# A change to a kernel

A Trainium2 kernel in raw Bass. Each change is traced through the code before it is run; then its result is given, and at the end why.

## The inputs

From the reference program:

~~~python
D_MODEL = 2048
BATCH = 1
SEQ = 256
DEPTH = 1
CHUNK = 64
PLE_DIM = 256
EPS = 1e-6
ATT_HEAD_DIM = 64
ATT_WIDTH = D_MODEL // 2
ATT_HEADS = ATT_WIDTH // ATT_HEAD_DIM
BAND_CHUNKS = 9
MAX_REL_DIST = 256
GLA_HEADS = 4
GLA_WIDTH = D_MODEL // 2
GLA_DV = GLA_WIDTH // GLA_HEADS
GLA_KEY_WIDTH = GLA_WIDTH // 2
GLA_DK = GLA_KEY_WIDTH // GLA_HEADS
GLA_GATE_RANK = 16
GLA_GATE_TAU = 16.0
MIX_WIDTH = ATT_WIDTH + GLA_WIDTH
IN_SPLITS = (ATT_WIDTH, ATT_WIDTH, ATT_WIDTH,
             GLA_KEY_WIDTH, GLA_KEY_WIDTH,
             GLA_WIDTH, GLA_WIDTH,
             GLA_GATE_RANK)
IN_PROJ_WIDTH = sum(IN_SPLITS)
D_FF = 5632
CONV_WIDTH = 3
HEAD_DIM = 64
A_Q_HEADS = 16
A_KV_HEADS = 4
A_GROUP = A_Q_HEADS // A_KV_HEADS
WINDOW = 128
B_HEADS = 16
BLOCK = 128
D_FF_2 = ((8 * D_MODEL // 3 + 255) // 256) * 256
A_Q_W = A_Q_HEADS * HEAD_DIM
A_KV_W = A_KV_HEADS * HEAD_DIM
B_W = B_HEADS * HEAD_DIM
IN_WIDTH = sum(IN_SPLITS_2)
_drawn_inputs = setup_inputs
def setup_inputs(seed=0):
    out = dict(first_inputs(seed))
    for name, value in second_inputs(seed + 1).items():
        if name != "x":
            out[name + "_2"] = value
    return out
def setup_inputs(seed=0):
    import zlib
    import numpy as np
    out = dict(_drawn_inputs(seed))
    spreads = {}
    factors = {'b_ffn_conv': 3.537,
     'norm_ple_w': 6.219,
     'norm_mix_g_2': 5.25,
     'sink_logits_2': 34.841,
     'norm_ffn_g_2': 4.071,
     'norm_final_g_2': 7.633}
    for name, (base, spread) in spreads.items():
        noise = np.random.default_rng([zlib.crc32(name.encode()), seed]).standard_normal(out[name].shape)
        drawn = base * np.exp(spread * noise) if base else spread * noise
        out[name] = __import__('jax').numpy.asarray(drawn.astype(out[name].dtype))
    for name, factor in factors.items():
        out[name] = (out[name] * factor).astype(out[name].dtype)
    return out
~~~

## The kernel

This version passes the check below. Parts that the changes do not touch are left out, as marked.

~~~python
from contextlib import ExitStack
import concourse.bass as bass
from concourse import mybir
F32 = mybir.dt.float32
F32R = mybir.dt.float32r
ACT = mybir.ActivationFunctionType
ALU = mybir.AluOpType
AXX = mybir.AxisListType.X
P = 128
T = 256
TB = T // P
D = 2048
KT = D // P
NT = 512
# ... lines 15 to 22 left out
GLA_HEADS = 4
GLA_DK = 128
GLA_DV = 256
GLA_KW = GLA_HEADS * GLA_DK
GLA_W = GLA_HEADS * GLA_DV
# ... lines 28 to 37 left out
FKT = FF // P
# ... lines 39 to 44 left out
C_IN1 = 0
C_OUT1 = C_IN1 + GATE1 // NT * 8
C_UP1 = C_OUT1 + D // NT * 8
C_DOWN1 = C_UP1 + 2 * FF // NT * 8
C_PROJ = C_DOWN1 + D // NT * FKT // 2
C_PLE = C_PROJ + D // NT
C_IN2 = C_PLE + D // NT * 8
C_BR = C_IN2 + 8704 // NT * 8
# ... lines 53 to 76 left out
N_IN1, N_F1, N_PLE, N_END1, N_IN2, N_F2, N_END2 = range(7)
# ... lines 78 to 82 left out
STATE_SLOT, ATTN_SLOT, OUT_SLOT, ROOT_SLOT = 33, 37, 41, 45
# ... lines 84 to 94 left out
def landed(n):
    return sum(2 if m < C_OUT1 and (m - C_IN1) // 8 in QK_TILES else 1 for m in range(n % RING, n + 1, RING))
# ... lines 97 to 108 left out
def two_blocks_kernel(nc, x, p, norm_mix_w, w_in, rel_bias, w_gate_up, b_gate, gla_norm_w, w_out, norm_ffn_w,
# ... lines 110 to 112 left out
    with ctx:
        def sem(name):
            return ctx.enter_context(nc.semaphore(name))
# ... lines 116 to 166 left out
        EN = sb("EN", [P, GLA_HEADS, T], at=o1)
        AT = sb("AT", [P, TB * GLA_HEADS, P], at=o1 + 4096)
        BIAS = sb("BIAS", [P, HEADS, 3 * P], at=o1 + 8192)
        o2 = o1 + 32768
        EB = sb("EB", [P, GLA_HEADS, T], at=o2)
        KE = sb("KE", [P, TB, GLA_KW], at=o2 + 4096)
        QD = sb("QD", [P, GLA_HEADS, T], at=o2 + 8192)
        KI = sb("KI", [P, GLA_HEADS, T], at=o2 + 12288)
        ST = sb("ST", [P, 3, GLA_HEADS, GLA_DV], at=o2 + 16384)
# ... lines 176 to 178 left out
        osq = sb("osq", [P, TB, GLA_HEADS], at=o2 + 31744)
        osm = sb("osm", [P, TB, GLA_HEADS], at=o2 + 31808)
        osr = sb("osr", [P, TB, GLA_HEADS], at=o2 + 31872)
        oiv = sb("oiv", [P, TB, GLA_HEADS], at=o2 + 31936)
        gnw = sb("gnw", [P, GLA_DV // P], at=o2 + 32000)
# ... lines 184 to 207 left out
        norm_rows = sb("norm_rows", [6 * KT + GLA_DV // P, P], at=base)
        conv_rows = sb("conv_rows", [2 * FKT, 4, P], at=base + 512)
        PP = sb("PP", [P, TB, D], at=base)
# ... lines 211 to 238 left out
        acc = ctx.enter_context(nc.psum_tensor("acc", [P, 2, TB, NT], F32))
        tp = ctx.enter_context(nc.psum_tensor("tp", [P, 4, NT], F32))
        def acc_bank(n):
            return acc[:, n // 2, n % 2, :]
        w_loaded = [sem(f"w_loaded{s}") for s in range(RING)]
        hi_done, lo_done, chunk_used = sem("hi_done"), sem("lo_done"), sem("chunk_used")
        acc_free = [sem("acc_free0"), sem("acc_free1")]
# ... lines 246 to 281 left out
        def slices_of(count):
            return lambda n: (acc_free[n % 2], pair(count, n % 2) + n // 2 + 1)
# ... lines 284 to 290 left out
        def evacuated(n):
            return acc_free[n % 2], A_IN1 + n // 2 + 1
# ... lines 293 to 303 left out
        def _(sp):
# ... lines 305 to 326 left out
            for n in range(KT // CHUNK_KT):
                cols = slice(n * T, (n + 1) * T)
                sp.dma_start(X[:, :, cols], x[:, cols].rearrange("(a p) n -> p a n", p=P)).then_inc(x_in[n], 16)
                load(w_in, CHUNK_KT * n, slice(QG1, QG1 + NT), C_IN1, n)
            def queries_and_keys(n, i):
                for q in range(KT // CHUNK_KT):
                    j = C_IN1 + 8 * n + q
# ... lines 334 to 339 left out
            for n in range(1, GATE1 // NT):
                if n in QK_TILES:
                    queries_and_keys(n, QK_TILES.index(n))
                else:
                    col = (VA1 + V_TILES.index(n) * NT if n in V_TILES else
                           RG1 + R_TILES.index(n) * NT if n in R_TILES else QG1 + n * NT)
                    tile(w_in, col, KT, C_IN1 + 8 * n, 0)
# ... lines 347 to 356 left out
            for n in range(D // NT):
                load(w_ple_proj, 0, bass.ds(n * NT, NT), C_PROJ, n)
            plain(w_ple_gate, C_PLE, 0, D // NT)
            plain(w_in2, C_IN2, 0, 8704 // NT)
# ... lines 361 to 376 left out
        def _(pool):
# ... lines 378 to 404 left out
            pool.wait_ge(chunk_used, 3)
# ... lines 406 to 409 left out
            pool.wait_ge(chunk_used, 20)
# ... lines 411 to 415 left out
            pool.memset(AT[:], 0.0).then_inc(at_zero, 1)
            pool.wait_ge(at_copied, 1)
            pool.affine_select(out=AT[:], in_=AT[:], compare_op=ALU.is_ge, fill=0.0, base=0,
                               pattern=[[0, TB * GLA_HEADS], [1, P]], channel_multiplier=-1).then_inc(at_masked, 1)
            pool.wait_ge(inv_row_done, 1)
            for n in range(4 * (FF // NT)):
                pool.wait_ge(acc_free[n % 2], A_UP1 + n // 2 + 1)
# ... lines 423 to 425 left out
            pool.wait_ge(chunk_used, C_PROJ)
# ... lines 427 to 436 left out
            pool.wait_ge(acc_free[0], A_IN2 + 2)
# ... lines 438 to 444 left out
        def _(pe):
            def chunk(H, L, kt, base, j, a, first, last, it=None, per=0, into=acc):
                n = base + j
                pe.wait_ge(lo_done, (n if it is None else n + per * it) + 1)
                for k in range(CHUNK_KT):
                    for tb in range(TB):
                        cols = slice(tb * P, (tb + 1) * P)
                        o, s = into[:, a, tb, :] if into is acc else into[:, tb, :], n % RING
# ... lines 453 to 456 left out
                mm.then_inc(chunk_used, 1)
            def tile(H, L, nk, base, j0, a, count, it=None, per=0, each=1, kt0=0, between=None, groups=None, into=acc):
                if into is acc:
                    pe.wait_ge(acc_free[a], count if it is None else count + each * it)
# ... lines 461 to 512 left out
                        o = tp[:, banks(p)[h % 2], a:a + c]
                        mm = pe.matmul(o, Q[half(h), p, a:b], K[half(h), k_at(h), 0:c], start=True, stop=True)
                        if a:
                            mm.then_inc(s_full, 1)
            def turn_weights(p, g, B, extra=0):
                pe.wait_ge(p_scaled, 2 * g + 2)
                for h in range(2):
                    for b in range(3):
                        col = b * P + (extra if b else 0)
                        mm = pe.transpose(tp[:, banks(p)[h], b * P:(b + 1) * P], B[:, h, col:col + P], ident[:])
                    mm.then_inc(pt_full, 1)
            def weigh(p, B, v_of):
                o = tp[:, banks(p)[0], :]
                for kb in range(TB):
                    for h in range(2):
                        mm = pe.matmul(o[half(h), kb * P:T], v_of(2 * p + h, kb), B[:, h, kb * T:kb * T + T - kb * P],
                                       start=(kb == 0), stop=(kb == 1), skip_group_check=True)
                mm.then_inc(o_full, 1)
            pe.wait_ge(masks, 1)
# ... lines 532 to 538 stand in the diff
                pe.wait_ge(vec_ready, 1)
                rows_in = 6 * KT + GLA_DV // P
                pe.transpose(acc_bank(3)[:, 0:rows_in], norm_rows[:], ident[0:rows_in, 0:rows_in])
                for n in range(4):
                    mm = pe.transpose(acc_bank(2)[:, n * 2 * FKT:(n + 1) * 2 * FKT], conv_rows[:, n, :],
                                      ident[0:2 * FKT, 0:2 * FKT])
                mm.then_inc(vec_turned, 1)
            def x_landed(g):
                return x_in[g], 16
            def turn_next(q):
                turn_convs(q)
                if q < 6:
                    turn(x_cols, G_X1, [2 + q], x_landed, True)
            turn(x_cols, G_X1, range(2), x_landed, True)
            tile(AH, AL, KT, C_IN1, 0, 0, A_IN1, groups=G_X1, between=turn_next)
            def turn_four(m, block_of, bank):
                for b in range(4):
                    mm = pe.transpose(tp[:, bank, b * P:(b + 1) * P], block_of(b // TB, b % TB), ident[:])
                mm.then_inc(qk_turned, 1)
# ... lines 558 to 569 left out
            def gla_slot(s):
# ... lines 571 to 584 left out
                elif s == DECAY_SLOT + 1:
                    for tb in range(TB):
                        for h in range(GLA_HEADS):
# ... lines 588 to 590 left out
                elif GTURN_SLOT <= s < GTURN_SLOT + GLA_HEADS:
# ... lines 592 to 601 left out
                elif s in (STATE_SLOT, STATE_SLOT + 1):
                    if s == STATE_SLOT:
                        pe.wait_ge(ke_done, 1)
                        pe.wait_ge(qk_decayed, 2 * GLA_HEADS)
                        pe.wait_ge(*evacuated(3))
                    for h in range(2 * (s - STATE_SLOT), 2 * (s - STATE_SLOT) + 2):
                        for c in range(2):
                            rows_c = slice(c * LOOK, (c + 1) * LOOK)
                            mm = pe.matmul(tp[:, 2 * c + h // 2, (h % 2) * GLA_DV:(h % 2 + 1) * GLA_DV],
                                           KE[rows_c, 0, h * P:(h + 1) * P],
                                           P1[rows_c, 0, VG_COL + h * GLA_DV:VG_COL + (h + 1) * GLA_DV],
                                           start=True, stop=True)
                    mm.then_inc(upd_full, 1)
                elif s == STATE_SLOT + 3:
                    pe.wait_ge(state_done, GLA_HEADS)
                    for h in range(GLA_HEADS):
                        mm = pe.matmul(tp[:, h // 2, (h % 2) * GLA_DV:(h % 2 + 1) * GLA_DV],
                                       KE[0:LOOK, 1, h * P:(h + 1) * P],
                                       P1[0:LOOK, 1, VG_COL + h * GLA_DV:VG_COL + (h + 1) * GLA_DV],
                                       start=True, stop=True)
                    mm.then_inc(upd_full, 1)
                elif s == ATTN_SLOT:
                    pe.wait_ge(state_done, 2 * GLA_HEADS)
                    for tb in range(TB):
                        for h in range(GLA_HEADS):
                            cols = slice(tb * P, (tb + 1) * P)
                            mm = pe.matmul(tp[:, 2 + tb, h * P:(h + 1) * P], KI[:, h, cols], QD[:, h, cols],
                                           start=True, stop=True)
                    mm.then_inc(at_full, 1)
                elif OUT_SLOT <= s < OUT_SLOT + 4:
                    tb, hs = divmod(s - OUT_SLOT, 2)
# ... lines 633 to 643 stand in the diff
                                continue
                            mm = pe.matmul(o[half_ * LOOK:(half_ + 1) * LOOK, :],
                                           QD[:, h, c * LOOK:(c + 1) * LOOK], ST[:, c - 1, h, :],
                                           start=False, stop=True, skip_group_check=True)
                    mm.then_inc(og_full, 1)
            def band_slot(s):
                p = pair_at(BAND_SLOTS, s - WEIGHTS)
                if p is not None:
                    turn_weights(p, p, PB)
                p = pair_at(BAND_SLOTS, s)
                if p is not None:
                    if p >= 2:
                        pe.wait_ge(o_lo, p - 1)
                    pe.wait_ge((qk_copied, qk_copied_v)[p % 2], p // 2 + 1)
                    scores(p, p, QT1, KT1, lambda h: h // 2)
                p = pair_at(BAND_SLOTS, s - WEIGH)
                if p is not None:
                    pe.wait_ge(pt_copied, 2 * p + 2)
# ... lines 662 to 678 left out
            for n in range(1, GATE1 // NT):
                tile(AH, AL, KT, C_IN1 + 8 * n, 0, n % 2, A_IN1 + n // 2,
# ... lines 681 to 684 left out
            def narrow_tile(j0, a, count, it=None, between=None):
                pe.wait_ge(acc_free[a], count if it is None else count + 2 * it)
                for q in range(4):
# ... lines 688 to 691 left out
                    for k in range(4):
                        kt = 4 * q + k
                        for f in range(2):
                            o, cols = acc[:, a, f, :], slice(f * P, (f + 1) * P)
# ... lines 696 to 700 left out
                    mm.then_inc(chunk_used, 1)
# ... lines 702 to 738 left out
            for n in range(D // NT):
                tile(PTH, PTL, CHUNK_KT, C_PROJ, n, n % 2, A_PROJ + n // 2, groups=G_P)
            four_tiles(x_cols, G_PLE, AH, AL, C_PLE, A_PLE, slices_of(A_DOWN1), ahead=True,
                       after=turn_ahead(x_cols, G_X2, slices_scaled(X_PLE), 3))
            turned_tile(x_cols, G_X2, XH, XL, KT, C_IN2, 0, A_IN2, slices_scaled(X_PLE), ahead=True)
            tile(XH, XL, KT, C_IN2, 8, 1, A_IN2)
            tile(XH, XL, KT, C_IN2, 16, 0, A_IN2 + 1)
# ... lines 746 to 820 left out
            for n in range(W_TILE, S_TILE):
                tile(XH, XL, KT, C_IN2, 8 * n, n % 2, A_IN2 + n // 2,
                     between=lambda q: window_slot(8 * (n - W_TILE) + q))
            for n in range(S_TILE, IN2_TILES):
                tile(XH, XL, KT, C_IN2, 8 * n, n % 2, A_IN2 + n // 2,
# ... lines 826 to 842 left out
            def turn_h(it, first):
                def go(q):
                    if q != 1:
                        return
                    pe.wait_ge(acc_free[1], A_UP2[1] + it + 1)
# ... lines 848 to 872 left out
        def _(act):
            def hi(base, js, it=None, per=0):
                for j in js:
                    n = base + j
                    if n >= C_END:
                        continue
                    at = n if it is None else n + per * it
                    act.wait_ge(w_loaded[n % RING], 16 * landed(n) if it is None
                                else 16 * landed(n) + 16 * (per // RING) * it)
                    if it is not None or n >= RING:
                        act.wait_ge(chunk_used, at - RING + 1)
                    act.activation(WH[:, n % RING], WR[:, n % RING], ACT.Copy).then_inc(hi_done, 1)
            def turn(H, group, gs, w=None):
                for g in gs:
                    n = group + g
                    act.wait_ge(turned, n + 1)
                    if w is None:
                        last = act.activation(H[:, 2 * g:2 * g + 2, :].rearrange("p a t -> p (a t)"), tp[:, n % 4, :],
                                              ACT.Copy)
                    else:
                        for k in range(2):
                            last = act.activation(H[:, 2 * g + k, :], tp[:, n % 4, k * T:(k + 1) * T], ACT.Copy,
                                                  scale=gain(w, 2 * g + k))
                    last.then_inc(turned_hi, 1)
            def squares(ready, norm, slices=range(4)):
                for n in slices:
                    act.wait_ge(*ready(n))
                    if norm and n == 0:
                        act.wait_ge(sums, norm)
                    for tb in range(TB):
                        k = 8 * norm + 2 * n + tb
# ... lines 904 to 907 left out
            def sqrt_of(norm):
                act.wait_ge(mean, norm + 1)
                act.activation(sroot[:], smean[:], ACT.Sqrt).then_inc(root, 1)
            def hi_and_turn(base, j0, H, group, gs, w=None):
                for g in gs:
                    hi(base, [j0 + g - gs[0]])
                    turn(H, group, [g], w)
            def start(base, H, group, w, ready, norm, done=0):
                for n in range(4):
                    hi_and_turn(base, 4 + n, H, group, [4 + n], w)
                    if n >= done:
                        squares(ready, norm, [n])
                if done:
                    hi(base, [8])
                sqrt_of(norm)
            def plain(base, n_it, per=16):
                with act.Fori(0, n_it) as i:
                    hi(base, range(4, 4 + per), i, per)
            act.preload_act_table_set("sqrt_and_others")
            act.wait_ge(vec_ready, 1)
            for n in range(4):
                turn(AH, G_X1, [n], 0)
                hi(C_IN1, [n])
            for n in range(4):
# ... lines 932 to 939 stand in the diff
                if n >= 2:
                    act.wait_ge(pt_full, n - 1)
                act.activation(B[:, n % 2, 0:mid], S[:, n % 2, 0:mid], ACT.Exp, bias=M[:, h, 0:1],
                               accum_out=R[:, h, 0:1])
                act.activation(B[:, n % 2, mid:3 * P + 2 * extra], S[:, n % 2, mid:3 * P + 2 * extra], ACT.Exp,
                               bias=M[:, h, 1:2], accum_out=R[:, h, 1:2]).then_inc(e_done, 1)
            def copy_weights(p, g, B):
                for h in range(2):
                    act.wait_ge(pt_full, 2 * g + h + 1)
                    if g:
                        act.wait_ge(o_full, g)
                    act.activation(B[:, h, :], tp[:, banks(p)[h], 0:3 * P], ACT.Copy).then_inc(pt_copied, 1)
            def out_hi(H, kt, p, g):
                act.wait_ge(o_full, g + 1)
                act.activation(H[:, kt, :], tp[:, banks(p)[0], 0:T], ACT.Copy).then_inc(o_hi, 1)
            def copy_pair(Q, K, m, p, bank):
                if m % 2 == 0:
                    act.wait_ge(qk_turned, m + 1)
                    act.activation(Q[:, p, :], tp[:, bank, 0:T], ACT.Copy, scale=HD ** -0.5)
                    act.activation(K[:, p, :], tp[:, bank, T:2 * T], ACT.Copy).then_inc(qk_copied, 1)
            def gla_slot(s):
                if s == GATE_SLOT - 3:
                    act.wait_ge(masks, 6)
                    act.activation(ident_r[:], ident[:], ACT.Copy)
                    act.activation(mask_r[:], neg_mask[:], ACT.Copy).then_inc(masks_r, 1)
                elif s == GATE_SLOT - 2:
                    act.wait_ge(gate_in, 16)
                    act.wait_ge(gate_pad, 1)
                    act.activation(WGH, WG[:], ACT.Copy).then_inc(gate_hi, 1)
# ... lines 969 to 989 left out
                elif s == ATTN_SLOT:
                    act.wait_ge(at_full, 1)
                    act.wait_ge(at_zero, 1)
                    for half_ in range(2):
                        part = slice(half_ * LOOK, (half_ + 1) * LOOK)
                        for tb in range(TB):
                            last = act.activation(AT[part, tb * GLA_HEADS:(tb + 1) * GLA_HEADS, part],
                                                  tp[part, 2 + tb, :].rearrange("p (h t) -> p h t", h=GLA_HEADS)[:, :, part],
                                                  ACT.Copy)
                    last.then_inc(at_copied, 1)
                elif OUT_SLOT <= s < OUT_SLOT + 4:
                    tb, hs = divmod(s - OUT_SLOT, 2)
                    act.wait_ge(og_full, s - OUT_SLOT + 1)
                    for h in range(2 * hs, 2 * hs + 2):
                        k = tb * GLA_HEADS + h
                        if k:
                            act.wait_ge(og_squared, k)
                        act.activation(junk[:, 0:GLA_DV], tp[:, 2 * tb + hs, (h % 2) * GLA_DV:(h % 2 + 1) * GLA_DV],
                                       ACT.Square, accum_out=osq[:, tb, h:h + 1]).then_inc(og_squared, 1)
                    if k == 2 * GLA_HEADS - 1:
                        act.wait_ge(og_mean, 1)
                        act.activation(osr[:], osm[:], ACT.Sqrt).then_inc(og_root, 1)
                elif s in (ROOT_SLOT, ROOT_SLOT + 1):
                    hs = s - ROOT_SLOT
                    act.wait_ge(og_inv, 1)
                    for h in range(2 * hs, 2 * hs + 2):
                        last = act.activation(P1[:, 1, VG_COL + h * GLA_DV:VG_COL + (h + 1) * GLA_DV],
                                              tp[:, 2 + hs, (h % 2) * GLA_DV:(h % 2 + 1) * GLA_DV], ACT.Copy,
                                              scale=oiv[:, 1, h:h + 1])
                    last.then_inc(og_read_a, 1)
            def silu(n):
                act.wait_ge(chunk_used, C_IN1 + 8 * (n + 1))
                for tb in range(TB):
                    last = act.activation(P1[:, tb, (n - R_TILES[0]) * NT:(n - R_TILES[0] + 1) * NT], acc[:, n % 2, tb, :],
                                          ACT.Silu, scale=inv[:, N_IN1, tb:tb + 1])
                last.then_inc(acc_free[n % 2], 1)
# ... lines 1026 to 1041 left out
            act.wait_ge(inv_ready, N_IN1 + 1)
            for s in range(8, GATE1 // NT * 8):
                hi(C_IN1, [s + 4])
# ... lines 1045 to 1050 left out
            hi(C_OUT1, range(8, 18))
            for n in range(2):
                squares(slices_of(A_OUT1), N_F1, [n])
                hi(C_OUT1, range(18 + 6 * n, 24 + 6 * n))
# ... lines 1055 to 1057 left out
            hi(C_UP1, [4])
            turn(AH, G_F1, [6, 7], 1)
            squares(slices_of(A_OUT1), N_F1, [3])
            hi(C_UP1, [5])
            sqrt_of(N_F1)
            hi(C_UP1, range(6, 8))
            def evac_low(a, half, it):
                act.wait_ge(chunk_used, C_UP1 + 8 * half + 4 * a + 4 + 16 * it)
                act.activation(U[:, a], acc[:, a, :, T:2 * T], ACT.Copy).then_inc(u_low, 1)
            evac_low(0, 0, 0)
            hi(C_UP1, range(8, 10))
            act.wait_ge(inv_row_full, 1)
            act.activation(inv_row[:, 0, :], tp[:, 0, 0:T], ACT.Copy, scale=-1.0).then_inc(inv_row_done, 1)
# ... lines 1071 to 1079 left out
            def up1(it, split, done=0):
                for half in range(2):
# ... lines 1082 to 1084 left out
                    split(range(j + (0 if half else done), j + 2))
                    start_conv(0, half, it)
                    split([j + 2])
                    act.wait_ge(conv_done, 4 * it + 2 * half + 1)
                    act.activation(CV[:, 0], CV[:, 0], ACT.Gelu_apprx_tanh).then_inc(gelu_done, 1)
                    split([j + 3])
                    evac_low(1, half, it)
                    split(range(j + 4, j + 6))
                    start_conv(1, half, it)
                    split([j + 6])
                    act.wait_ge(h_ready, 2 * it + half + 1)
                    act.activation(BH[:, bass.ds(it * 4 + 2 * half, 2), :], CV[:, 0], ACT.Copy).then_inc(h_hi, 1)
                    split([j + 7])
            up1(0, lambda js: hi(C_UP1, js), 2)
            with act.Fori(1, FF // NT) as i:
                up1(i, lambda js: hi(C_UP1, js, i, 16))
            plain(C_DOWN1 + 4, 18, 4)
            hi(C_DOWN1, [80])
            turn(PTH, G_P, [0])
# ... lines 1104 to 1110 stand in the diff
                act.wait_ge(chunk_used, C_PLE + 8 * (a + 1) + 16 * it)
                if not first:
                    act.wait_ge(x_scaled, X_PLE + 2 * it + a)
                for tb in range(TB):
                    last = act.activation(GT[:, tb, :], acc[:, a, tb, :], ACT.Sigmoid, scale=inv[:, N_PLE, tb:tb + 1])
                last.then_inc(acc_free[a], 1)
            for n in range(D // NT - 1):
                hi(C_PLE + 8 * n, range(8 if n == 0 else 4, 12))
                gate(n % 2, n // 2, first=(n == 0))
            for n in range(3):
                hi(C_PLE, [28 + n])
                if n < 2:
                    squares(slices_scaled(X_PLE), N_END1, [n])
            hi_and_turn(C_PLE, 31, XH, G_X2, range(4), 3)
            gate(1, 1)
            hi(C_PLE, [35])
            start(C_IN2, XH, G_X2, 3, slices_scaled(X_PLE), N_END1, done=2)
            hi(C_IN2, [9])
            for n in range(4):
                hi(C_IN2, [10 + n])
                squares(slices_scaled(X_NORM), N_IN2, [n])
            sqrt_of(N_IN2)
            hi(C_IN2, range(14, 28))
            act.preload_act_table_set("natural_log_exp_and_others")
            def copy_window(q):
                m = PAIRS + q
                if q in (0, 2):
                    act.wait_ge(qk_turned, m + 1)
                    act.activation(QT2[:, 2 * q:2 * q + 2, :].rearrange("p a t -> p (a t)"), tp[:, q, :], ACT.Copy,
                                   scale=HD ** -0.5).then_inc(qk_copied, 1)
                elif q == 4:
                    act.wait_ge(qk_turned, m + 1)
                    act.activation(KT2[:, 0:2, :].rearrange("p a t -> p (a t)"), tp[:, q - 4, :],
                                   ACT.Copy).then_inc(qk_copied, 1)
            for s in range(8 * (S_TILE - W_TILE)):
                hi(C_IN2, [28 + s])
# ... lines 1147 to 1163 left out
            def gates(n):
                a = (S_TILE + n) % 2
                act.wait_ge(chunk_used, C_IN2 + 8 * (S_TILE + n + 1))
                if n == 4:
                    act.wait_ge(o_full, 2 * PAIRS)
                for tb in range(TB):
                    last = act.activation(PG[:, tb, n * NT:(n + 1) * NT], acc[:, a, tb, :], ACT.Sigmoid,
                                          scale=inv[:, N_IN2, tb:tb + 1])
                last.then_inc(acc_free[a], 1)
                if 8 * n < STICK_SLOTS[-1] + WEIGHTS:
                    act.preload_act_table_set("natural_log_exp_and_others")
            for s in range(8 * (IN2_TILES - S_TILE)):
                hi(C_IN2, [8 * S_TILE + 4 + s])
# ... lines 1177 to 1195 left out
            hi(C_BR, range(4, 12))
            with act.Fori(1, D // NT - 1) as i:
                hi(C_BR, range(4, 12), i, 8)
            hi(C_BR, range(28, 32))
            hi_and_turn(C_BR, 32, MH, G_M2, range(4))
            hi_and_turn(C_OUT2, 4, MH, G_M2, range(4, 8))
            hi(C_OUT2, range(8, 30))
            hi_and_turn(C_OUT2, 30, AH, G_F2, range(4), 4)
            hi(C_OUT2, range(34, 36))
            start(C_UP2, AH, G_F2, 4, slices_of(A_OUT2), N_F2)
            def up2(it, split):
                split(range(8, 12))
                act.wait_ge(inv_ready, N_F2 + 1)
                act.wait_ge(chunk_used, C_UP2 + 8 + 16 * it)
                for tb in range(TB):
                    s = act.activation(SG[:, tb, :], acc[:, 0, tb, :], ACT.Silu, scale=inv[:, N_F2, tb:tb + 1])
                s.then_inc(acc_free[0], 1)
                split(range(12, 20))
                split(range(20, 22))
                for b in range(2):
                    act.wait_ge(hb_turned, 2 * it + b + 1)
                    act.activation(BH[:, bass.ds(it * 4 + 2 * b, 2), :].rearrange("p a t -> p (a t)"), tp[:, b, :],
                                   ACT.Copy).then_inc(hb_hi, 1)
                split(range(22, 24))
            with act.Fori(0, FF // NT) as i:
                up2(i, lambda js: hi(C_UP2, js, i, 16))
            act.preload_act_table_set("sqrt_and_others")
            hi(C_DOWN2, range(8, 4 + FKT // 2))
            for n in range(1, D // NT):
                hi(C_DOWN2 + n * (FKT // 2), range(4, 8))
                squares(slices_of(A_DOWN2), N_END2, [n - 1])
                hi(C_DOWN2 + n * (FKT // 2), range(8, 4 + FKT // 2))
# ... lines 1228 to 1233 left out
            for n in range(2):
                for tb in range(TB):
                    xs = X[:, tb, n * NT:(n + 1) * NT]
                    last = act.activation(xs, xs, ACT.Copy, scale=inv[:, N_END2, tb:tb + 1])
                last.then_inc(scaled_act, 1)
        @block.vector
        def _(dve):
            def lo(base, js, it=None, per=0):
                for j in js:
                    n = base + j
                    if n >= C_END:
                        continue
                    at = n if it is None else n + per * it
                    dve.wait_ge(hi_done, at + 1)
                    dve.tensor_tensor(WL[:, n % RING], WR[:, n % RING], WH[:, n % RING].bitcast(F32),
                                      ALU.subtract).then_inc(lo_done, 1)
# ... lines 1250 to 1263 left out
            def norm(n):
                dve.wait_ge(squared, 8 * (n + 1))
                dve.tensor_reduce(ssum[:], ss[:], AXX, ALU.add).then_inc(sums, 1)
                dve.wait_ge(sums, n + 1)
                dve.tensor_scalar(smean[:], ssum[:], 1.0 / D, EPS, ALU.mult, ALU.add).then_inc(mean, 1)
                dve.wait_ge(root, n + 1)
                dve.reciprocal(inv[:, n, :], sroot[:]).then_inc(inv_ready, 1)
                dve.wait_ge(inv_ready, n + 1)
            def scaled(dst, a, base, it, n):
                dve.wait_ge(chunk_used, base + 8 * (a + 1) + 16 * it)
                for tb in range(TB):
                    last = dve.tensor_scalar(dst(tb), acc[:, a, tb, :], inv[:, n, tb:tb + 1], None, ALU.mult)
                last.then_inc(acc_free[a], 1)
            def residual(n, a, end, it=0, per=0):
                dve.wait_ge(chunk_used, end + per * it)
                for tb in range(TB):
                    xs = X[:, tb, bass.ds(n * NT, NT)]
                    last = dve.tensor_tensor(xs, acc[:, a, tb, :], xs, ALU.add)
                last.then_inc(acc_free[a], 1)
            def lo_and_turn(base, j0, H, L, group, gs, w=None):
                for g in gs:
                    lo(base, [j0 + g - gs[0]])
                    turn(H, L, group, [g], w)
            def residuals(base, per, last, first=4):
                for n in range(D // NT):
                    if n < D // NT - 1:
                        lo(base + n * per, range(4 if n else first, 4 + per))
                    else:
                        last()
                    residual(n, n % 2, base + (n + 1) * per)
            dve.memset(smean[:], 0.0).then_inc(acc_free[0], 1)
            dve.memset(WGS[:, KT * 2 * RANK:].bitcast(F32), 0.0).then_inc(gate_pad, 1)
            dve.wait_ge(vec_turned, 1)
            dve.tensor_copy(vec[:, 0:KT], acc_bank(3)[:, 0:KT]).then_inc(vec_ready, 1)
# ... lines 1298 to 1311 stand in the diff
            def copy_pair(Q, K, m, p, bank):
                if m % 2:
                    dve.wait_ge(qk_turned, m + 1)
                    dve.tensor_scalar(Q[:, p, :], tp[:, bank, 0:T], HD ** -0.5, None, ALU.mult)
                    dve.tensor_copy(K[:, p, :], tp[:, bank, T:2 * T]).then_inc(qk_copied_v, 1)
            def normalise(n, h, B, R, C, extra=0):
                mid = P + extra
                dve.wait_ge(e_done, n + 1)
                dve.reciprocal(C[:, h, :], R[:, h, :]).then_inc(rec_done, 1)
                dve.wait_ge(rec_done, n + 1)
                dve.tensor_scalar(B[:, n % 2, 0:P], B[:, n % 2, 0:P], C[:, h, 0:1], None, ALU.mult)
                dve.tensor_scalar(B[:, n % 2, mid:mid + T], B[:, n % 2, mid:mid + T], C[:, h, 1:2], None,
                                  ALU.mult).then_inc(p_scaled, 1)
            def out_lo(H, L, kt, p, g):
                dve.wait_ge(o_hi, g + 1)
                dve.tensor_tensor(L[:, kt, :], tp[:, banks(p)[0], 0:T], H[:, kt, :].bitcast(F32),
                                  ALU.subtract).then_inc(o_lo, 1)
            def state(c, h, bank):
                upd = tp[:, bank, (h % 2) * GLA_DV:(h % 2 + 1) * GLA_DV]
# ... lines 1331 to 1336 left out
            def gla_slot(s):
# ... lines 1338 to 1345 left out
                elif s == UP_SLOT:
                    dve.wait_ge(gla_in, 48)
                    dve.wait_ge(logit_full, 1)
                    for tb in range(TB):
                        dve.scalar_tensor_tensor(LG[:, tb, :], tp[:, 2 + tb, :], inv[:, N_IN1, tb:tb + 1], bgb[:],
# ... lines 1351 to 1365 left out
                elif GTURN_SLOT <= s < GTURN_SLOT + GLA_HEADS:
# ... lines 1367 to 1372 left out
                elif s == STATE_SLOT + 1:
                    dve.wait_ge(upd_full, 2)
                    for h in range(GLA_HEADS):
                        state(0, h, h // 2)
                elif s == STATE_SLOT + 2:
                    for h in range(GLA_HEADS):
                        state(1, h, 2 + h // 2)
                elif s == STATE_SLOT + 3:
                    dve.wait_ge(upd_full, 3)
                    dve.wait_ge(state_done, 2 * GLA_HEADS)
                    for h in range(GLA_HEADS):
                        state(2, h, h // 2)
                elif s == OUT_SLOT + 3:
                    dve.wait_ge(og_squared, 2 * GLA_HEADS)
                    dve.tensor_scalar(osm[:], osq[:], 1.0 / GLA_DV, EPS, ALU.mult, ALU.add).then_inc(og_mean, 1)
                elif s in (ROOT_SLOT, ROOT_SLOT + 1):
                    hs = s - ROOT_SLOT
                    if hs == 0:
# ... lines 1391 to 1393 left out
                    for h in range(2 * hs, 2 * hs + 2):
                        last = dve.tensor_scalar(P1[:, 0, VG_COL + h * GLA_DV:VG_COL + (h + 1) * GLA_DV],
                                                 tp[:, hs, (h % 2) * GLA_DV:(h % 2 + 1) * GLA_DV],
# ... lines 1397 to 1410 left out
                dve.tensor_reduce(rmax[:, h, 1:2], SB[:, n % 2, P:3 * P], AXX, ALU.max).then_inc(s_max, 1)
                dve.wait_ge(s_max, n + 1)
                dve.tensor_scalar(nmax[:, h, :], rmax[:, h, :], -1.0, None, ALU.mult).then_inc(s_neg, 1)
            def yg(n):
                i = n - R_TILES[0]
                cols = slice(VG_COL + i * NT, VG_COL + (i + 1) * NT)
                dve.wait_ge(*evacuated(n))
                if i == 0:
                    dve.wait_ge(og_read_a, TB)
                dve.tensor_tensor(P1[:, :, cols], P1[:, :, cols], P1[:, :, i * NT:(i + 1) * NT],
                                  ALU.mult).then_inc(yg_done, 1)
            def band_slot(s):
                p = pair_at(BAND_SLOTS, s - TURN_IN)
                if p is not None:
                    copy_pair(QT1, KT1, p, p, banks(p)[1])
                for late in range(2):
                    p = pair_at(BAND_SLOTS, s - late)
                    if p is not None:
# ... lines 1429 to 1439 stand in the diff
            for s in range(8, GATE1 // NT * 8):
                if s <= ROOT_SLOT + 1:
                    lo(C_IN1, [s + 4])
                    gla_slot(s)
                else:
                    band_slot(s)
                n = s // 8
                if s == 8:
                    scaled(to_p1(0), 0, C_IN1, 0, N_IN1)
                if s % 8 == 7 and n < R_TILES[0]:
                    scaled(to_p1(n), n % 2, C_IN1, n // 2, N_IN1)
                if s == SILU_SLOT + 1:
                    yg(R_TILES[0])
            yg(R_TILES[1])
            dve.wait_ge(gnw_in, 1)
            lo_and_turn(C_OUT1, 4, ZH, ZL, G_Y1 - 4, range(4, 8), gnw)
            def last_lo(base, group, w, ahead=4):
                def go():
                    lo(base, range(28, 30))
                    lo_and_turn(base, 30, AH, AL, group, range(ahead), w)
                    lo(base, range(30 + ahead, 36))
                return go
            residuals(C_OUT1, 8, last_lo(C_OUT1, G_F1, 1, 6), first=8)
            lo(C_UP1, [4])
            turn(AH, AL, G_F1, [6, 7], 1)
            lo(C_UP1, [5])
            norm(N_F1)
# ... lines 1467 to 1470 left out
            lo(C_UP1, range(6, 8))
            def evac_u(a, half, it):
                dve.wait_ge(u_low, 4 * it + 2 * half + a + 1)
                dve.tensor_tensor(U[:, a], acc[:, a, :, 0:T], U[:, a], ALU.add).then_inc(acc_free[a], 1)
# ... lines 1475 to 1494 left out
                    split(range(j + 4, j + 6))
                    taps(1, half, it)
                    dve.wait_ge(gelu_done, 2 * it + half + 1)
                    dve.wait_ge(conv_done, 4 * it + 2 * half + 2)
                    dve.tensor_tensor(CV[:, 0], CV[:, 0], CV[:, 1], ALU.mult).then_inc(h_ready, 1)
                    split([j + 6])
                    dve.wait_ge(h_hi, 2 * it + half + 1)
                    rows_h = bass.ds(it * 4 + 2 * half, 2)
                    dve.tensor_tensor(BL[:, rows_h, :], CV[:, 0], BH[:, rows_h, :].bitcast(F32),
                                      ALU.subtract).then_inc(h_lo, 1)
                    split([j + 7])
            with dve.Fori(0, FF // NT) as i:
                up1(i, lambda js: lo(C_UP1, js, i, 16))
            def last_down():
                lo(C_DOWN1, range(70, 81))
                turn(PTH, PTL, G_P, [0])
                lo(C_DOWN1, [81])
                lo_and_turn(C_DOWN1, 82, AH, AL, G_PLE, range(4), 2)
# ... lines 1513 to 1522 stand in the diff
            def gated(n):
                dve.wait_ge(acc_free[n % 2], A_PLE + n // 2 + 1)
                cols = slice(n * NT, (n + 1) * NT)
                dve.tensor_tensor(GT[:], GT[:], PP[:, :, cols], ALU.mult).then_inc(g_mul, 1)
                dve.wait_ge(g_mul, n + 1)
                dve.tensor_tensor(X[:, :, cols], X[:, :, cols], GT[:], ALU.add).then_inc(x_scaled, 1)
            for n in range(D // NT - 1):
                lo(C_PLE + 8 * n, range(8 if n == 0 else 4, 12))
                gated(n)
            lo(C_PLE, range(28, 31))
            lo_and_turn(C_PLE, 31, XH, XL, G_X2, range(4), 3)
            gated(D // NT - 1)
            lo(C_PLE, [35])
            lo_and_turn(C_IN2, 4, XH, XL, G_X2, range(4, 8), 3)
            lo(C_IN2, [8])
            norm(N_END1)
            dve.wait_ge(fw_in, 16)
            for n in range(D // NT):
                lo(C_IN2, [9 + n])
# ... lines 1542 to 1546 left out
            lo(C_IN2, [13])
            norm(N_IN2)
# ... lines 1549 to 1552 left out
            def in2_pair(i, first):
                if not first:
                    lo(C_IN2, range(4, 12), i, 16)
                scaled(to_pq(2 * i), 0, C_IN2, i, N_IN2)
                lo(C_IN2, range(14 if first else 12, 20), i, 16)
                scaled(to_pq(2 * i + 1), 1, C_IN2, i, N_IN2)
            in2_pair(0, True)
            lo(C_IN2, range(20, 28))
            scaled(to_pq(2), 0, C_IN2, 1, N_IN2)
# ... lines 1562 to 1574 left out
                dve.tensor_reduce(rmax2[:, h, 1:2], s[:, P + 1:P + T + 2], AXX, ALU.max).then_inc(s_max, 1)
                dve.wait_ge(s_max, n + 1)
                dve.tensor_scalar(nmax2[:, h, :], rmax2[:, h, :], -1.0, None, ALU.mult).then_inc(s_neg, 1)
            def copy_window(q):
                m = PAIRS + q
                if q in (1, 3):
                    dve.wait_ge(qk_turned, m + 1)
                    dve.tensor_scalar(QT2[:, 2 * q:2 * q + 2, :].rearrange("p a t -> p (a t)"), tp[:, q, :],
                                      HD ** -0.5, None, ALU.mult).then_inc(qk_copied_v, 1)
                elif q == 5:
                    dve.wait_ge(qk_turned, m + 1)
                    dve.tensor_copy(KT2[:, 2:4, :].rearrange("p a t -> p (a t)"),
                                    tp[:, q - 4, :]).then_inc(qk_copied_v, 1)
            dve.wait_ge(sk_in, 16)
            dve.wait_ge(kd_done, 3)
            for s in range(8 * (S_TILE - W_TILE)):
                if s < WINDOW_SLOTS[0]:
                    copy_window(s)
                for late in range(2):
# ... lines 1594 to 1605 stand in the diff
                q = s - STICK_TURN
                if q >= 0:
                    copy_pair(QT3, KT3, PAIRS + 6 + q, q, q % 4)
                if s % 8 == 7:
                    n = W_TILE + s // 8
                    scaled(to_pq(n), n % 2, C_IN2, n // 2, N_IN2)
            def softplus_argument(h):
                i = h % 4
                z = tp[:, banks(h // 2)[h % 2], 0:3 * P]
                dve.wait_ge(z_full, h + 1)
                dve.tensor_scalar(SM[:, i, :], z, 0.0, None, ALU.max).then_inc(m_done, 1)
                dve.wait_ge(m_done, h + 1)
                dve.scalar_tensor_tensor(SE[:, i, :], SM[:, i, :], -2.0, z, ALU.mult, ALU.add).then_inc(z_read, 1)
            for s in range(8 * (IN2_TILES - S_TILE)):
                for late in range(2):
                    p = pair_at(STICK_SLOTS, s - late)
                    if p is not None:
                        softplus_argument(2 * p + late)
                lo(C_IN2, [8 * S_TILE + 4 + s])
# ... lines 1625 to 1633 left out
            lo(C_BR, range(4, 8))
            dve.wait_ge(acc_free[0], A_BR[0])
            dve.wait_ge(acc_free[1], A_BR[1])
            def merge(n, second, first=None):
                ga, gb = PG[:, :, bass.ds(n * NT, NT)], PG[:, :, bass.ds(n * NT + D, NT)]
                dve.wait_ge(chunk_used, 8 * n + (C_BR + 4))
                dve.tensor_tensor(ga, acc[:, 0] if first is None else first, ga, ALU.mult).then_inc(acc_free[0], 1)
                second()
                dve.wait_ge(chunk_used, 8 * n + (C_BR + 8))
                dve.tensor_tensor(gb, acc[:, 1], gb, ALU.mult).then_inc(acc_free[1], 1)
                dve.wait_ge(acc_free[0], n + (A_BR[0] + 1))
                dve.wait_ge(acc_free[1], n + (A_BR[1] + 1))
                dve.tensor_tensor(ga, ga, gb, ALU.add).then_inc(m_ready, 1)
            merge(0, lambda: lo(C_BR, range(8, 12)), tp[:, 0:TB, :])
            with dve.Fori(1, D // NT - 1) as i:
                lo(C_BR, range(4, 8), i, 8)
                merge(i, lambda: lo(C_BR, range(8, 12), i, 8))
            lo(C_BR, range(28, 32))
# ... lines 1652 to 1655 left out
            norm(N_F2)
            def up2(it, split):
                split(range(8, 20))
                dve.wait_ge(chunk_used, C_UP2 + 16 + 16 * it)
                dve.wait_ge(acc_free[0], A_UP2[0] + it + 1)
                for tb in range(TB):
                    s = dve.scalar_tensor_tensor(HB[:, tb, :], acc[:, 1, tb, :], inv[:, N_F2, tb:tb + 1], SG[:, tb, :],
                                                 ALU.mult, ALU.mult)
                s.then_inc(acc_free[1], 1)
# ... lines 1665 to 1672 left out
            with dve.Fori(0, FF // NT) as i:
                up2(i, lambda js: lo(C_UP2, js, i, 16))
            for n in range(D // NT):
                if n == 0:
                    lo(C_DOWN2, range(8, 4 + FKT // 2))
                else:
                    lo(C_DOWN2 + n * (FKT // 2), range(4, 12))
# ... lines 1680 to 1685 left out
                    lo(C_DOWN2 + n * (FKT // 2), range(12, 4 + FKT // 2))
                if n < D // NT - 1:
                    residual(n, n % 2, C_DOWN2 + (n + 1) * (FKT // 2))
            dve.wait_ge(chunk_used, C_END)
            for tb in range(TB):
                xs = X[:, tb, D - NT:]
                dve.tensor_tensor(xs, acc[:, 1, tb, :], xs, ALU.add).then_inc(last_added, 1)
# ... lines 1693 to 1696 left out
            norm(N_END2)
# ... lines 1698 to 1726 left out
~~~

## The check

Each version is built for the chip and then run in the instruction-level simulator with its race detector on. The run must end, and the outputs must be finite and agree with the reference within bounds. A version can fail by a data race, a semaphore race, a deadlock, NaN or inf, wrong values, a read of memory that it has not written, or a refusal by the build. The simulator fills memory that was never written with NaN and refuses most reads of bytes that still belong to an earlier tile.

## Change 1, to the kernel above

~~~diff
--- before.py
+++ after.py
@@ -532,7 +532,7 @@
             pe.wait_ge(norm_first, 16)
             pe.transpose(acc_bank(3)[:, 0:KT], norm_rows[0:KT, :], ident[0:KT, 0:KT]).then_inc(vec_turned, 1)
             def turn_convs(q):
-                if q != 6:
+                if q != 5:
                     return
                 pe.wait_ge(norms_in, 16 * 6)
                 pe.wait_ge(convs_in, 16 * 4)
@@ -633,11 +633,13 @@
                     if s == OUT_SLOT:
                         pe.wait_ge(at_masked, 1)
                         pe.wait_ge(state_done, 3 * GLA_HEADS)
-                    for h in range(2 * hs, 2 * hs + 2):
-                        o = tp[:, 2 * tb + hs, (h % 2) * GLA_DV:(h % 2 + 1) * GLA_DV]
-                        pe.matmul(o, AT[:, tb * GLA_HEADS + h, :],
+                    pair_h = range(2 * hs, 2 * hs + 2)
+                    for h in pair_h:
+                        pe.matmul(tp[:, 2 * tb + hs, (h % 2) * GLA_DV:(h % 2 + 1) * GLA_DV], AT[:, tb * GLA_HEADS + h, :],
                                   P1[:, tb, VG_COL + h * GLA_DV:VG_COL + (h + 1) * GLA_DV],
                                   start=(h % 2 == 0), stop=True, skip_group_check=True)
+                    for h in pair_h:
+                        o = tp[:, 2 * tb + hs, (h % 2) * GLA_DV:(h % 2 + 1) * GLA_DV]
                         for half_ in range(2):
                             c = 2 * tb + half_
                             if c == 0:
@@ -932,8 +934,9 @@
                 turn(AH, G_X1, [4 + n], 0)
                 hi(C_IN1, [4 + n])
                 squares(lambda n: (turned, G_X1 + 2 * n + 2), N_IN1, [n])
+            hi(C_IN1, range(8, 10))
             sqrt_of(N_IN1)
-            hi(C_IN1, range(8, 12))
+            hi(C_IN1, range(10, 12))
             def exps(n, h, S, B, M, R, extra=0):
                 mid = P + extra
                 act.wait_ge(s_neg, n + 1)
@@ -1104,7 +1107,13 @@
             hi(C_DOWN1, [81])
             hi_and_turn(C_DOWN1, 82, AH, G_PLE, range(4), 2)
             hi(C_DOWN1, range(86, 92))
-            hi(C_PROJ, range(4, 8))
+            for n in range(D // NT):
+                if n % 2:
+                    act.wait_ge(chunk_used, C_PROJ + n + 1)
+                    for tb in range(TB):
+                        last = act.activation(PP[:, tb, n * NT:(n + 1) * NT], acc[:, 1, tb, :], ACT.Copy)
+                    last.then_inc(acc_free[1], 1)
+                hi(C_PROJ, [4 + n])
             start(C_PLE, AH, G_PLE, 2, slices_of(A_DOWN1), N_PLE)
             def gate(a, it, first=False):
                 act.wait_ge(inv_ready, N_PLE + 1)
@@ -1298,14 +1307,15 @@
             for n in range(8):
                 turn(AH, AL, G_X1, [n], 0)
                 lo(C_IN1, [n])
-            norm(N_IN1)
-            lo(C_IN1, range(8, 10))
+            lo(C_IN1, [8])
             dve.wait_ge(vec_turned, 2)
             dve.tensor_copy(gnw[:], acc_bank(3)[:, 6 * KT:6 * KT + GLA_DV // P]).then_inc(gnw_in, 1)
             dve.tensor_copy(vec[:, KT:6 * KT], acc_bank(3)[:, KT:6 * KT]).then_inc(vec_ready, 1)
             dve.tensor_copy(vec[:, 6 * KT:], acc_bank(2)[:, 0:8 * FKT]).then_inc(acc_free[1], 1)
             dve.wait_ge(vec_ready, 2)
             dve.tensor_tensor(nw[:, 3, :], nw[:, 3, :], nw[:, 5, :], ALU.mult).then_inc(vec_ready, 1)
+            lo(C_IN1, [9])
+            norm(N_IN1)
             lo(C_IN1, range(10, 12))
             def to_p1(n):
                 return lambda tb: P1[:, tb, n * NT:(n + 1) * NT]
@@ -1429,11 +1439,11 @@
                         if p == 0:
                             dve.wait_ge(bias_masked, 1)
                         maxima(2 * p + late)
-                lo(C_IN1, [s + 4])
                 for late in range(2):
                     p = pair_at(BAND_SLOTS, s - SECOND - 1 - late)
                     if p is not None:
                         normalise(2 * p + late, 2 * p + late, PB, rsum, rrec)
+                lo(C_IN1, [s + 4])
                 p = pair_at(BAND_SLOTS, s - WEIGH)
                 if p is not None:
                     out_lo(ZH, ZL, p, p, p)
@@ -1513,10 +1523,11 @@
                 lo(C_DOWN1, range(86, 92))
             residuals(C_DOWN1, FKT // 2, last_down, first=8)
             for n in range(D // NT):
-                dve.wait_ge(chunk_used, C_PROJ + n + 1)
-                for tb in range(TB):
-                    last = dve.tensor_copy(PP[:, tb, n * NT:(n + 1) * NT], acc[:, n % 2, tb, :])
-                last.then_inc(acc_free[n % 2], 1)
+                if n % 2 == 0:
+                    dve.wait_ge(chunk_used, C_PROJ + n + 1)
+                    for tb in range(TB):
+                        last = dve.tensor_copy(PP[:, tb, n * NT:(n + 1) * NT], acc[:, 0, tb, :])
+                    last.then_inc(acc_free[0], 1)
                 lo(C_PROJ, [4 + n])
             lo_and_turn(C_PLE, 4, AH, AL, G_PLE, range(4, 8), 2)
             norm(N_PLE)
@@ -1594,12 +1605,12 @@
                     p = pair_at(WINDOW_SLOTS, s - late)
                     if p is not None:
                         window_maxima(2 * p + late)
-                lo(C_IN2, [28 + s])
                 for late in range(2):
                     p = pair_at(WINDOW_SLOTS, s - SECOND - 1 - late)
                     if p is not None:
                         h = 2 * p + late
                         normalise(HEADS + h, h, PB2, rsum2, rrec2, 1)
+                lo(C_IN2, [28 + s])
                 p = pair_at(WINDOW_SLOTS, s - WEIGH)
                 if p is not None:
                     out_lo(AH, AL, p, p, PAIRS + p)
~~~

### Trace

1. The diff, in order.
 a. `turn_convs` fires at q=5 instead of 6: acc banks 2 and 3, `vec_turned`.
 b. OUT slot: both heads' AT matmuls come before the state matmuls; one `tp` bank per slot.
 c. ACT: chunks 8 and 9 are split before `sqrt_of(N_IN1)`, chunks 10 and 11 after.
 d. ACT takes odd projection tiles: PP columns, `acc[:, 1]`, `acc_free[1]`.
 e. DVE start: lo 8, vec copies, lo 9, norm, lo 10 and 11.
 f. Band slots: `normalise` before `lo(C_IN1, [s + 4])`.
 g. DVE keeps only even projection tiles.
 h. Window slots: the same swap as f with `lo(C_IN2, [28 + s])`.

2. Hunk a. Does PE overwrite or read something too early at q=5? Tile 0 uses a=0, acc banks 0 and 1. The transposes go to banks 2 and 3. Bank 3's earlier content is read by `tensor_copy(vec[:, 0:KT], ...)`, which increments `vec_ready`, and `pe.wait_ge(vec_ready, 1)` stands before the transpose. The rows are covered by `norms_in` 96 and `convs_in` 64, which move with the function. At q=5 `turn(x_cols, G_X1, [7], ...)` now follows the conv transposes, so group 7 waits for those DMAs. Their issue lines are left out. No printed line makes them depend on chunk 6 or 7, so no cycle is shown.

3. Hunks c and e together. Is there a loop among ACT, DVE and PE? `hi` waits on `chunk_used` at n-RING+1. RING is not printed; the pipelines run four ahead, and with four slots chunk 8 waits for 5 and chunk 9 for 6. Those need chunks 0 to 5, whose lo parts come from DVE's first loop. That loop needs turns up to group 7, which PE issues at q=5 without needing chunk 8 or 9. So hi 8 and 9 complete.

4. Continuing: DVE does lo 8 (`hi_done` 9), then waits `vec_turned` 2 (first transpose plus convs), then copies and increments `acc_free[1]`. PE tile 1 needs that count for its first matmul, but neither hi 8 nor hi 9 needs tile 1. Lo 9 waits for `hi_done` 10, which ACT reaches before its sqrt. DVE then enters `norm`: `squared` 8 was issued by ACT before hi 8, DVE sends `mean`, ACT is at `sqrt_of`, `root` returns. ACT goes on to hi 10 and 11, which need chunk counts 7 and 8 from tile 0. Had lo 10 stood before norm, ACT would have been stuck in sqrt; it stands after. The cycle does not form.

5. Values in e. `wait_ge(vec_ready, 2)` still precedes the nw product, and copies from banks 2 and 3 still finish before the `acc_free[1]` increment admits tile 1. `inv` is first read by later users after `inv_ready`. Order only is changed.

6. Hunk b. Do the PSUM written bits survive the new order? For tb=0, hs=0 the bank is tp 0. The h=0 AT matmul has start=True: the Trainium skill's PSUM page says this clears the whole bank's bits on the quadrants written, here all four. It writes columns 0-255. The h=1 matmul has start=False on columns 256-511, whose bits are clear, so it overwrites. Now the state matmuls run with start=False. For c=0 they are skipped; c=1 writes partitions 64-127 where the bits are set, so they add. No clear falls between. Last trip, tb=1, hs=1, bank 3: c=2 and 3 add `ST[:, 1]` and `ST[:, 2]`. Each destination gets the same addends in the same order. `mm` is always bound by half 1, and the last matmul in program order carries `og_full`; the TensorE page gives program-order completion. The masks and `state_done` waits still precede the group.

7. Hunks d and g: coverage. n=0 and 2 on DVE use `acc[:, 0]` and columns 0-511, 1024-1535; n=1 and 3 on ACT use `acc[:, 1]` and columns 512-1023, 1536-2047. All four are evacuated once. The banks are disjoint, so ACT and DVE may read together. ACT Copy from PSUM fp32 into SBUF is legal.

8. Can ACT write PP over bytes still in use? PP sits at `base`, which other buffers share. ACT waits `chunk_used` C_PROJ+2. PE's projection tile 1 waited `acc_free[1]` A_PROJ, whose last increment is DVE's residual n=3. That follows all DVE work of the FFN, and PE's down matmuls precede the chunk. So the chain DVE to PE to ACT covers those users. Aliases on left-out lines cannot be checked further.

9. Is the `acc_free[1]` count still ordered with two incrementing engines? DVE gives A_PROJ; PE projection 1; ACT gives A_PROJ+1; PE projection 3 waits for it; ACT gives A_PROJ+2, which the following a=1 gate tile needs. Each increment is behind the preceding one.

10. Who orders ACT's PP writes before DVE's reads? `gated(1)` waits `acc_free[1]` A_PLE+1, incremented by ACT's `gate(1, 0)` later in the same strict FIFO, after the counts of both copies. `gated(3)` waits A_PLE+2. Even tiles: DVE's own copies raised `acc_free[0]`, and `gated(0)` waits past that count. Closed.

11. Deadlock in d. At n=1 ACT waits for chunk C_PROJ+1; its hi was issued by `hi(C_DOWN1, range(86, 92))`, since C_PROJ = C_DOWN1+88, and 91 is projection chunk 3. DVE's lo 86 to 91 precede residual 3. Of ACT's copies, projection 3 needs only the n=1 copy. DVE's lo 5 needs hi 5, after that copy. All progress.

12. Hunks f and h. Does `normalise` need the chunk whose lo was postponed? At slot s it waits `e_done`. ACT's `hi` for s+4 needs `chunk_used` s+1 (four slots), not lo s+4. `exps` needs `s_neg`, from maxima already above, and for n>=2 `pt_full` n-1, from PE's transposes of the preceding pair. DVE has issued lo through s+3, so PE can run past slot s. `maxima` at the same place already waits for PE's scores under that supply. PE's `turn_weights` waits `p_scaled`, which the swap only brings earlier. The slot constants are left out; a cycle would need the preceding pair's transposes more than three slots beyond this normalise, which no printed line suggests. Window slots: chunk 24+s runs while 28+s is split, the same distance. B, R and C buffers keep DVE order.

13. Weighing: no hunk yields a certain fault. The riskiest new access is ACT's write of odd PP columns read by DVE; `dve.wait_ge(acc_free[n % 2], A_PLE + n // 2 + 1)` closes it. The residual risk is a cycle through unprinted slot constants in f and h. The forecast is that the version passes.

Verdict before the run: it passes the check (chance of passing: 88 in 100).

### Result

The version passed the check. It also gave the right result on a Trainium2 chip.

## Why change 1 passed

A near version deadlocked:

~~~text
DeadlockException: Deadlock detected!
simulate(): machine quiescent with 15 timeline(s) still parked — deadlock:
  Core 0: ACT waits for DVE, DVE waits for ACT.
  The program has branches, so an instruction said to be still to come may never run.
  Core 0: ACT is stuck at I-11569 (Activation, kernel.py:912): mean (Sem123) is 0 and must be >= 1. DVE I-14310 (TensorScalarPtr, kernel.py:1276) would add 1, but com
~~~

From that version to this one:

~~~diff
--- before.py
+++ after.py
@@ -935,6 +935,7 @@
                 hi(C_IN1, [4 + n])
                 squares(lambda n: (turned, G_X1 + 2 * n + 2), N_IN1, [n])
+            hi(C_IN1, range(8, 10))
             sqrt_of(N_IN1)
-            hi(C_IN1, range(8, 12))
+            hi(C_IN1, range(10, 12))
             def exps(n, h, S, B, M, R, extra=0):
                 mid = P + extra
~~~

The easiest break is the start-up handshake between ScalarE and VectorE. VectorE now runs `lo(C_IN1, [8])` and `lo(C_IN1, [9])` before `norm(N_IN1)`. Each `lo` waits `dve.wait_ge(hi_done, at + 1)`, so these two need `hi_done` 9 and 10, while the start-up loop gives only 8, for chunks 0 to 7.

The added `hi(C_IN1, range(8, 10))` supplies the two missing increments before ScalarE enters `sqrt_of(N_IN1)`, whose first line waits for `mean`. Only `norm` raises `mean`. VectorE therefore reaches `norm`, ScalarE returns `root`, and chunks 10 and 11 follow on both engines.

The near version kept `hi(C_IN1, range(8, 12))` after the square root. The message shows ScalarE stuck with `mean` 0, needing 1, and VectorE's I-14310 still to add it. From the code, the likely stop on VectorE is the first new `lo`, which needs `hi_done` 9 while ScalarE sits in front of the ninth increment; the printed part of the message does not name that wait.

The deciding rule comes from the code: each queue meets its waits in order, so neither engine may wait for an increment that the other has placed behind a wait which only the first engine's own later work can end. The kernel before the change called `norm(N_IN1)` first, which protected the late `hi`. The passing version also gave the right result on the chip.

The trace in hindsight. Steps 3 and 4 decided it: `hi` 8 and 9 complete without anything behind `norm`, and `squared` reaches 8 before them, so VectorE gets through both new `lo` calls and raises `mean`. Step 4's remark about "lo 10" before `norm` names the same mechanism by which the near version stopped at, likely, `lo` 8.

Steps 3 and 12 take four ring slots from the look-ahead because RING is not printed. Step 2 lacks the issue lines of the row loads, step 8 the left-out aliases, step 12 the slot constants. The pass settles these doubts for the simulator, and the run on the chip gave the right result.

To carry over. When work is moved ahead of a two-way handshake between two in-order engines, count the increments that the moved waits need, and check that the other engine issues all of them before its own wait in that handshake.
